# A change to a kernel

A Trainium2 kernel in Tile. Each change is traced through the code before it is run; then its result is given, and at the end why.

## The inputs

From the reference program:

~~~python
D_MODEL = 1024
BATCH = 1
SEQ = 256
DEPTH = 2
GRID_W = 64
CTX_LEN = 256
CONV_DIM = 512
CONV_WIDTH = 31
NA_HEADS = 8
NA_HEAD_DIM = 64
NA_DIM = NA_HEADS * NA_HEAD_DIM
NA_KH_MAX = 8
NA_KW = 16
C_HEADS = 16
C_KV_HEADS = 4
C_GROUP = C_HEADS // C_KV_HEADS
C_HEAD_DIM = 64
C_WINDOW = 128
C_BLOCK = 128
ROPE_BASE = 10000.0
N_GROUPS = 4
EXPERTS_PER_GROUP = 4
N_EXPERTS = N_GROUPS * EXPERTS_PER_GROUP
TOP_K = 2
D_EXPERT = 256
LN_EPS = 1e-5
NEG_INF = -1e30
kernel_name = 'hybrid_conv_natten_swa_hmoe_dit'
_drawn_inputs = setup_inputs
def setup_inputs(seed: int = 0) -> dict:
    key = jax.random.key(seed)
    ks = iter(jax.random.split(key, 32))
    f32 = jnp.float32
    n_even = (DEPTH + 1) // 2
    n_odd = DEPTH // 2
    beta = (8.0 * DEPTH) ** -0.25
    ab_cols = 2 * CONV_DIM + 3 * NA_DIM
    gqa_cols = (C_HEADS + 2 * C_KV_HEADS) * C_HEAD_DIM
    def nrm(shape, scale):
        return jax.random.normal(next(ks), shape, f32) * scale
    return {
        'x': nrm((BATCH, SEQ, D_MODEL), 1.0),
        'c': nrm((BATCH, D_MODEL), 1.0),
        'ctx': nrm((BATCH, CTX_LEN, D_MODEL), 1.0),
        'c_ctx': nrm((D_MODEL,), 1.0),
        'ada_w': nrm((DEPTH, D_MODEL, 6 * D_MODEL), 0.5 * D_MODEL ** -0.5),
        'ada_b': nrm((DEPTH, 6 * D_MODEL), 0.02),
        'ln_g': 1.0 + nrm((DEPTH, 2, D_MODEL), 0.02),
        'ln_b': nrm((DEPTH, 2, D_MODEL), 0.02),
        'ab_w_in': nrm((n_even, D_MODEL, ab_cols), D_MODEL ** -0.5),
        'ab_b_in': nrm((n_even, ab_cols), 0.02),
        'conv_w': nrm((n_even, CONV_WIDTH, CONV_DIM), CONV_WIDTH ** -0.5),
        'conv_b': nrm((n_even, CONV_DIM), 0.02),
        'conv_ln_g': 1.0 + nrm((n_even, CONV_DIM), 0.02),
        'conv_ln_b': nrm((n_even, CONV_DIM), 0.02),
        'na_rpb': nrm((n_even, NA_HEADS, 2 * NA_KH_MAX - 1, 2 * NA_KW - 1), 0.1),
        'ab_w_out': nrm((n_even, CONV_DIM + NA_DIM, D_MODEL), beta * (CONV_DIM + NA_DIM) ** -0.5),
        'ab_b_out': nrm((n_even, D_MODEL), 0.02),
        'gqa_w_in': nrm((n_odd, D_MODEL, gqa_cols), D_MODEL ** -0.5),
        'gqa_sink': nrm((n_odd, C_HEADS), 0.5),
        'gqa_w_out': nrm((n_odd, C_HEADS * C_HEAD_DIM, D_MODEL), beta * (C_HEADS * C_HEAD_DIM) ** -0.5),
        'router_group': nrm((DEPTH, D_MODEL, N_GROUPS), D_MODEL ** -0.5),
        'router_expert': nrm((DEPTH, D_MODEL, N_EXPERTS), D_MODEL ** -0.5),
        'exp_w_gate': nrm((DEPTH, N_EXPERTS, D_MODEL, D_EXPERT), D_MODEL ** -0.5),
        'exp_w_up': nrm((DEPTH, N_EXPERTS, D_MODEL, D_EXPERT), D_MODEL ** -0.5),
        'exp_w_down': nrm((DEPTH, N_EXPERTS, D_EXPERT, D_MODEL), beta * D_EXPERT ** -0.5),
    }
def setup_inputs(seed=0):
    import zlib
    import numpy as np
    out = dict(_drawn_inputs(seed))
    spreads = {}
    factors = {'ctx': 5.114,
     'ada_b': 6.403,
     'ab_b_in': 8.0,
     'conv_b': 8.0,
     'conv_ln_g': 52.905,
     'conv_ln_b': 51.701,
     'na_rpb': 64.0,
     'ab_b_out': 8.0,
     'gqa_sink': 64.0}
    for name, (base, spread) in spreads.items():
        noise = np.random.default_rng([zlib.crc32(name.encode()), seed]).standard_normal(out[name].shape)
        drawn = base * np.exp(spread * noise) if base else spread * noise
        out[name] = jnp.asarray(drawn.astype(out[name].dtype))
    for name, factor in factors.items():
        out[name] = (out[name] * factor).astype(out[name].dtype)
    return out
~~~

## The kernel

This version passes the check below. Parts that the changes do not touch are left out, as marked.

~~~python
from contextlib import ExitStack, contextmanager
from itertools import chain
import numpy as np
import concourse.bass as bass
import concourse.bacc as bacc
import concourse.tile as tile
from concourse import mybir
from concourse.bass_utils import run_bass_kernel_spmd
F32 = mybir.dt.float32
F32R = mybir.dt.float32r
BF = mybir.dt.bfloat16
I32 = mybir.dt.int32
AF = mybir.ActivationFunctionType
OP = mybir.AluOpType
# ... lines 15 to 40 left out
TAIL0 = 2
# ... lines 42 to 59 left out
    after = {}
# ... lines 61 to 102 left out
def plan1():
# ... lines 104 to 110 left out
    at = {}
    for x, c in ORDER1:
        at[x, c] = n
# ... lines 114 to 124 left out
    for u, e in enumerate(map(experts, UNITS)):
# ... lines 126 to 130 left out
        for f in range(2):
            lo = ("DVE", .6) if u == N - 1 else ("POOL", 1.25)
# ... lines 133 to 169 left out
    at = {}
    for x, c in ORDER0:
        at[x, c] = n
# ... lines 173 to 217 left out
class Kern:
    def __init__(self, ctx, tc, d, out):
        self.tc, self.nc, self.d, self.out = tc, tc.nc, d, out
        self.C = ctx.enter_context(tc.tile_pool(name="consts", bufs=1))
# ... lines 222 to 230 left out
        self.tiles = {}
        self.issued = 0
        self.after = {}
# ... lines 234 to 237 left out
        self.wq = []
        self.limit = 1 << 30
        self.W = None
# ... lines 241 to 250 left out
        self.W = old
# ... lines 252 to 292 left out
    def take(self, i=None):
        t, self.held = self.tiles.pop(min(self.tiles) if i is None else i)
        return t
    def release(self, held=None):
        held = held or self.held
        if self.lent or held[0] is self.raw:
            self.free.append(held)
        self.pump()
    def part(self, name):
        self.turn[name] ^= 1
        return self.wsp.tile([128, 2048], F32R, name=f"{name}{self.turn[name]}")
    def split(self, pool=False, n=1, bufs=None, low=False):
        w = self.take()
        h, l = bufs or (self.part("wh"), self.part("wl"))
        for i in range(n):
            s = slice(i * 2048 // n, (i + 1) * 2048 // n)
            if pool:
                self.nc.gpsimd.tensor_scalar(h[:, s], w[:, s], 1.0, 0.0, op0=OP.mult, op1=OP.add)
            else:
                self.nc.scalar.copy(h[:, s], w[:, s])
            (self.nc.gpsimd if pool or low else self.nc.vector).tensor_tensor(l[:, s], w[:, s], h[:, s].bitcast(F32), op=OP.subtract)
        self.release()
        return h, l
    def split_steps(self, n):
        w, held = self.take(), self.held
# ... lines 318 to 336 left out
    def pv(self):
        return self.ps.tile([128, 512], F32, name="pv", bufs=1)
    def aux(self):
        return self.ps.tile([128, 512], F32, name="aux", bufs=1)
# ... lines 341 to 344 left out
    def rowload(self, pool, name, src, n, bufs=1):
# ... lines 346 to 348 left out
    def load_consts(self):
# ... lines 350 to 358 left out
        self.ident = self.cb[:, C_ID:C_ID + 128]
# ... lines 360 to 366 left out
        self.rout = P.tile([128, 2, 8, 32], F32, name="rout")
# ... lines 368 to 453 left out
        self.nc.scalar.activation(self.C.tile([128, 1], F32, name="tab"), self.ident[:, 0:1], f)
    def transposes(self, src, k0, p=None):
        p = self.tp() if p is None else p
        for k in range(4):
            self.nc.tensor.transpose(p[:, k * 128:(k + 1) * 128], src[:, (k0 + k) * 128:(k0 + k + 1) * 128], self.ident)
        return p
    def hl_from(self, h, l, src, bias=None):
        if bias is None:
            self.nc.scalar.copy(h, src)
            self.nc.vector.tensor_tensor(l, src, h.bitcast(F32), op=OP.subtract)
        else:
            self.nc.scalar.activation(h, src, AF.Identity, bias=bias)
            self.nc.vector.scalar_tensor_tensor(l, src, bias, h.bitcast(F32), op0=OP.add, op1=OP.subtract)
    def inproj0(self, M, bo):
        nc, d, W = self.nc, self.d, self.W
# ... lines 469 to 485 left out
        w, held = self.take(), self.held
        nxt = self.part("wh"), self.part("wl")
        def cut(i):
            s = slice(i * 512, i * 512 + 512)
            nc.scalar.copy(nxt[0][:, s], w[:, s])
            nc.gpsimd.tensor_tensor(nxt[1][:, s], w[:, s], nxt[0][:, s].bitcast(F32), op=OP.subtract)
        lo = None
        for kt in range(8):
# ... lines 494 to 499 left out
            nc.scalar.copy(uh[:, kt], u)
            if lo:
                lo()
            lo = lambda kt=kt, u=u: nc.vector.tensor_tensor(ul[:, kt], u, uh[:, kt].bitcast(F32), op=OP.subtract)
        lo()
        self.release(held)
# ... lines 506 to 509 left out
        def conv(i):
# ... lines 511 to 516 left out
            for t in range(31):
                self.bgq.append(lambda t=t: tap(t))
# ... lines 519 to 533 left out
        parts = [nxt, self.split()]
        for c in range(8):
# ... lines 536 to 541 left out
            if c == 0:
# ... lines 543 to 546 left out
                nc.scalar.dma_start(self.rout, d["rout"])
# ... lines 548 to 552 left out
            parts.append(self.split())
            self.bg(TAPS_IN[c])
        pv = [self.mm() for _ in range(4)]
        for half in range(2):
            w = parts[8 + half]
            for t in range(4):
                for k in range(4):
                    kt = half * 4 + k
                    sl, ts = slice(k * 512, k * 512 + 512), slice(t * 128, t * 128 + 128)
                    self.mm3(pv[t], (uh[:, kt, ts], ul[:, kt, ts]), (w[0][:, sl], w[1][:, sl]), kt == 0, kt == 7)
            self.ada(ADA_IN[8 + half])
            self.bg(TAPS_IN[8 + half])
        for t in range(4):
            nc.scalar.copy(v[:, t, :], pv[t])
        return qT, kT, v, acc
    def attend(self, jobs, scores, vap, out, pa=None, sinks=None, hook=None):
        nc, W = self.nc, self.W
        S, P, T, R = {}, {}, {}, {}
# ... lines 571 to 573 left out
        def exps(i):
# ... lines 575 to 580 left out
            P[i] = pa[i % 4] if pa else W.tile([128, 512], F32, name="pexp", bufs=5)
# ... lines 582 to 591 left out
        def flip(i):
# ... lines 593 to 595 left out
            for k in range(nk // 128):
                nc.tensor.transpose(t[:, k * 128:(k + 1) * 128], p[:, k * 128:(k + 1) * 128], self.ident)
            T[i] = W.tile([128, 512], F32, name="pT", bufs=4)
            nc.scalar.copy(T[i][:, :nk], t[:, :nk])
        def pv(j):
            nk = jobs[j][2]
            po = self.pv()
            for k in range(nk // 128):
                for s in range(2):
                    nc.tensor.matmul(po[64 * s:64 * s + 64, :128], vap(jobs[j + s], k),
                                     T[j + s][:, k * 128:(k + 1) * 128], start=(k == 0),
                                     stop=(k == nk // 128 - 1), skip_group_check=True)
            del T[j], T[j + 1]
            return lambda: out(jobs[j], po)
        for i in range(n + 5):
# ... lines 611 to 621 left out
            if i % 2 and 0 <= i - 5 < n:
                done = pv(i - 5)
# ... lines 624 to 627 left out
    def attn0(self, M, bo, qT, kT, v, acc):
        nc, d, W = self.nc, self.d, self.W
# ... lines 630 to 634 left out
        def load_rp():
            hp = len(rp)
            rp.append(ra[:, hp % 2])
# ... lines 638 to 665 left out
        def hook(i):
            if i in WO_AT0:
                wo.append(self.split_steps(8))
# ... lines 669 to 675 left out
            if i > 32:
                banks.append(self.mm())
                nc.scalar.copy(banks[-1], bo[:, 0:512])
# ... lines 679 to 683 left out
        def cstats(t):
            p = self.tp()
            for i in range(4):
                nc.tensor.transpose(p[:, i * 128:(i + 1) * 128], acc[:, i, t // 2, t % 2 * 128:t % 2 * 128 + 128],
                                    self.ident)
# ... lines 689 to 691 left out
            nc.scalar.copy(cn[t], p)
            nc.vector.bn_stats(cst[:, t], p)
            nc.vector.bn_aggr(cmv[:, t], cst[:, t])
        def conv_ln():
# ... lines 696 to 704 left out
            for i in range(4):
                p = self.tp()
                for t in range(4):
                    nc.tensor.transpose(p[:, t * 128:(t + 1) * 128], cn[t][:, i * 128:(i + 1) * 128], self.ident)
# ... lines 709 to 712 left out
        for t in range(4):
            self.bgq.append(lambda t=t: cstats(t))
# ... lines 715 to 718 left out
    def outproj(self, l, cath, catl, tiles, order, base, hook=None, bias=None, banks=None):
        nc, T = self.nc, len(tiles)
        st, ends = {}, {}
        def bank(h):
            p = self.mm()
            if bias is not None:
                nc.scalar.copy(p, bias[:, h * 512:h * 512 + 512])
# ... lines 726 to 759 left out
        for n, g in enumerate(order[:2]):
            w = self.wq.pop(0)
# ... lines 762 to 768 left out
            if n == 0:
                self.wq.append(self.split())
                self.wq.append(self.split(bufs=[self.area(i, [2048], F32R) for i in ((0, 1) if l else (0, 2))], low=l == 0))
        name = {x: f"{x}{i}" for x, i in self.turn.items()}
        if l == 0:
            *steps, td, lg = self.tokens(tiles)
        else:
            self.lend_parts(len(self.stream), *(f"{x}{i ^ 1}" for x, i in self.turn.items()))
# ... lines 777 to 779 left out
        w = self.wq
        self.wq = []
# ... lines 782 to 814 left out
        if l:
            assert self.issued == self.at1[LENT1]
            self.free.append((self.hl, "H1", self.issued + 1))
# ... lines 818 to 823 left out
        parts = [*name.values(), *(f"{x}{i}" for x, i in self.turn.items())]
# ... lines 825 to 844 left out
    def logits(self, p, w, x):
        for kt in range(8):
            j = 32 * (kt % 4)
            self.nc.tensor.matmul(p[j:j + 32, :x(kt).shape[1]], w[:, kt], x(kt), start=(kt < 4), stop=(kt > 3),
                                  skip_group_check=True)
    def four(self, p):
        return p[:, 128:256].rearrange("p (j n) -> p n j", j=4)[:, 0:20]
    def tokens1(self):
        nc, W, P = self.nc, self.W, self.nc.gpsimd
        gb = self.affine(1)
        lg = self.C.tile([128, 2, 20], F32, name="lg")
        R = W.tile([128, 512], F32, name="pexp", bufs=5)
        R, self.lgt = R[:, :256].rearrange("p (k n) -> p k n", k=8), R[:, 256:].rearrange("p (t n) -> p t n", t=2)
        nc.vector.tensor_tensor(R, self.rout[:, 1], gb[:, 0, :, 1:2].to_broadcast([128, 8, 32]), op=OP.mult)
        td = [[], []]
        q = self.pv()
        self.logits(q, self.rout[:, 1], lambda kt: gb[:, 1, kt, 1:2])
# ... lines 862 to 868 left out
        def token(E, t, h):
            n = self.nt(2 + t)
            s = slice(h * 512, h * 512 + 512)
            x[t, h] = self.C.tile([128, 512], F32, name=("rope", "ada4")[h]) if t else W.tile([128, 512], F32, name="pexp", bufs=5)
# ... lines 873 to 879 left out
        def whole(t):
            nc.vector.tensor_scalar(lT[t], q[t][:, :128], cv, None, op0=OP.add)
            nc.tensor.transpose(q[t][:, 128:256], lT[t], self.ident)
# ... lines 883 to 885 left out
        def high(t, h):
            s = slice(h * 512, h * 512 + 512)
            nc.scalar.copy(td[0][t][:, s], x[t, h])
        def low(t, h):
            s = slice(h * 512, h * 512 + 512)
            nc.vector.tensor_tensor(td[1][t][:, s], x[t, h], td[0][t][:, s].bitcast(F32), op=OP.subtract)
        def first():
            p = turn(0)
            for h in range(2):
                nc.scalar.copy(x[0][h], p[h])
            for h in range(2):
                list(token(P, 0, h))
            q.append(self.pv())
            logits(0)
            self.m5p = [self.row_mod(self.mm(), 4, 2, 1, h) for h in range(2)]
        def second():
# ... lines 902 to 909 left out
            for h in range(2):
                nc.scalar.copy(x[1][h], p[h])
# ... lines 912 to 916 left out
            q.append(self.aux())
# ... lines 918 to 927 left out
        return first, second, td, lg
    def rows_1(self):
        nc, P = self.nc, self.nc.gpsimd
        self.gb1 = self.area(4, [2, 1024])
        for i, name in enumerate(("ln_g", "ln_b")):
# ... lines 933 to 935 left out
        for h in range(2):
            s = slice(h * 512, h * 512 + 512)
            x = self.W.tile([128, 512], F32, name="pexp", bufs=5)
# ... lines 939 to 942 left out
    def tokens(self, tiles):
        nc, C = self.nc, self.C
# ... lines 945 to 947 left out
        tT = self.part("wh").bitcast(F32).rearrange("p (a k n) -> p a k n", a=2, k=8)
        td = self.dram.tile([T * 128, 1024], F32, name="td")
        tr = self.part("wl").bitcast(F32).rearrange("p (a n) -> p a n", a=2)
# ... lines 951 to 964 left out
        def back(t):
            x = tT[:, t % 2]
            p = self.pv()
            self.logits(p, self.rout[:, l], lambda kt: x[:, kt])
            yield
            lT = self.W.tile([128, 512], F32, name="pT", bufs=4)[:, :128]
            nc.scalar.copy(lT, p[:, :128])
            q = [self.mm(), self.mm()]
            for h in range(2):
                for k in range(4):
                    nc.tensor.transpose(q[h][:, k * 128:(k + 1) * 128], x[:, 4 * h + k], self.ident)
                if h == 0:
                    nc.tensor.transpose(p[:, 128:256], lT, self.ident)
            tt = tr[:, t % 2]
            def copies():
                nc.scalar.copy(tt[:, 0:512], q[0])
                (nc.scalar.copy if t > 1 else nc.vector.tensor_copy)(tt[:, 512:1024], q[1])
# ... lines 982 to 1019 left out
    def front(self, lg, O, M, T):
        nc, V, tl = self.nc, self.nc.vector, self.small
        pr = self.pv()
        nc.tensor.matmul(pr[:, :T * 16], self.tri, M.rearrange("p t e -> p (t e)"), start=True, stop=False,
                         skip_group_check=True)
        for t in range(T - 1):
            n = T - 1 - t
            nc.tensor.matmul(pr[:, (t + 1) * 16:T * 16].rearrange("p (t e) -> p t e", e=16), self.ones,
                             M[:, t:t + 1, :].to_broadcast([128, n, 16]), start=False, stop=(t == T - 2),
                             skip_group_check=True)
        for t in range(T):
            nc.tensor.matmul(pr[:, 128:144], self.ones, M[:, t], start=(t == 0), stop=(t == T - 1),
                             skip_group_check=True)
        R = pr[:, :T * 16].rearrange("p (t e) -> p t e", e=16)
        def weights():
# ... lines 1035 to 1038 left out
            V.tensor_tensor(dg, g4, gm[:, :, None].to_broadcast([128, T, 4]), op=OP.subtract)
# ... lines 1040 to 1044 left out
            V.tensor_tensor(ew, el[:, 1], el[:, 0], op=OP.subtract)
# ... lines 1046 to 1049 left out
            wt = tl("wt", [2, T])
            V.scalar_tensor_tensor(wt[:, 0], ew, 1.0, gp, op0=OP.add, op1=OP.mult)
            V.reciprocal(wt[:, 0], wt[:, 0])
            V.tensor_tensor(wt[:, 1], wt[:, 0], ew, op=OP.mult)
            yield wt
        weights = weights()
        return R, pr[:, 128:144], lambda: next(weights)
    def rank_key(self, pcnt, R, M, T, tl, key0):
# ... lines 1058 to 1066 left out
        V.tensor_tensor(c2, by(key, 0), by(key, 1), op=OP.is_gt)
        V.reduce_sum(posn, c2, axis=AX.X)
        V.tensor_tensor(c2, by(posn, 0), by(e16, 1), op=OP.is_equal)
        V.tensor_tensor(c2, c2, by(e16, 0), op=OP.mult)
        V.reduce_sum(perm, c2, axis=AX.X)
        V.tensor_copy(pi, perm)
        def room(tab):
# ... lines 1074 to 1079 left out
            V.tensor_tensor(left, cnt, left, op=OP.subtract)
# ... lines 1081 to 1089 left out
    def route(self, lg):
        nc, W, C, V = self.nc, self.W, self.C, self.nc.vector
# ... lines 1092 to 1100 left out
        rt = dict(idx=idx, dst=dst, O=O, cs=tl("cs", [E]))
# ... lines 1102 to 1105 left out
        def make(s, mask, n):
            for k in range(2):
                nc.scalar.mul(B[:, k, 0, :, :n], mask[:, k], cb[:, C_PID:C_PID + 1])
                V.tensor_tensor(B[:, k, 1, :, :n], mask[:, k], tau[:, :, None].to_broadcast([128, T, n]), op=OP.mult)
                nc.scalar.copy(B[:, k, 3, :, :n], mask[:, k])
                if k:
                    nc.scalar.copy(B[:, k, 2, :, :n], mask[:, k])
# ... lines 1113 to 1128 left out
        def late():
# ... lines 1130 to 1157 left out
            rt["wt"] = weights()
# ... lines 1159 to 1177 left out
    def gate_up(self, p, x, w, k):
        n = len(w)
        for kt in (2 * k, 2 * k + 1):
            for j, w_j in enumerate(w):
                r = slice(128 // n * j, 128 // n * (j + 1))
                self.nc.tensor.matmul(p[r], x(kt)[:, r], w_j[:, kt % 4 * 512:kt % 4 * 512 + 512], start=(kt == 0),
                                      stop=(kt == 7), skip_group_check=True)
    def h_t(self, h, p):
        for k in range(2):
            self.nc.tensor.transpose(p[:, k * 128:(k + 1) * 128], h[:, k * 128:(k + 1) * 128], self.ident)
        yield
        hT = self.W.tile([128, 2, 128], F32, name="hT", bufs=2)
        self.nc.scalar.copy(hT, p[:, :256].rearrange("p (k s) -> p k s", k=2))
        yield hT
    def down(self, p, hT, w, f):
        n = len(w)
        for k in range(2):
            o = k * 1024 + f * 512
            for j, w_j in enumerate(w):
                s = slice(128 // n * j, 128 // n * (j + 1))
                self.nc.tensor.matmul(p[s], hT[:, k, s], w_j[:, o:o + 512], start=(k == 0), stop=(k == 1),
                                      skip_group_check=True)
    def moe(self, td, rt, m5base, m5rows, consts):
        nc, W, V = self.nc, self.W, self.nc.vector
        S, N = 512, len(UNITS0)
# ... lines 1203 to 1206 left out
        def chunks(d, u, c):
            e = UNITS0[u]
            for x in experts(e):
                if (x, c) not in d:
                    d[x, c] = self.take(self.at0[x, c]), self.held
            w = [d[x, c][0] for x in e]
            def give():
                for x in experts(e):
                    if last(x)(u):
                        self.release(d.pop((x, c))[1])
# ... lines 1217 to 1223 left out
        def tr(u, h):
# ... lines 1225 to 1228 left out
            (V.tensor_copy if h else nc.scalar.copy)(X[u][:, 4 * h:4 * h + 4], p)
            yield
        def mm(u, k):
            if k == 0:
                P[u] = self.pv() if u % 2 else self.aux()
# ... lines 1234 to 1246 left out
                hT[u] = x
                yield
        def rows(u):
            ys[u] = m5rows(rt["cs"][:, u:u + 1], self.last[u][0] if u in self.last else None)
            yield
        def down(u, f):
            w, give = chunks(dw, u, 2)
            p = self.mm()
            self.down(p, hT[u], w, f)
            if f:
                give()
            yield
            if u == N - 1:
                end.append(p)
                if f == 0:
                    yield
                    return
                self.first = [self.mm() for h in range(2)]
                for i in range(TAIL0 - 1):
                    self.comb(0, i, self.first)
                self.overflow(4, S, td, rt, m5rows)
                self.join_first(0, rt["wt"], False)
                self.join_first(1, rt["wt"], True)
            for f, p in enumerate(end) if u == N - 1 else ((f, p),):
                s = slice(f * 512, f * 512 + 512)
                V.tensor_tensor(ys[u][:, s], p, ys[u][:, s], op=OP.mult)
            yield
        def scatter(u):
            self.scatter(yd, ys.pop(u), rt["dst"][:, u:u + 1], S, st)
            yield
        def turn(u):
            (b, held), o = self.borrow(), W.tile([128, 2, 4, 128], F32, name="rgb")
            self.last[u] = b[:, :1024], b[:, 1024:1536], held
            slot, mask = rt["last"]
            w = self.C.tile([128, 2, 4], F32, name="wlast")
            V.tensor_tensor(w, rt["wt"], mask[:, :, :, u], op=OP.mult)
            for k in range(2):
                for t in range(4):
                    i = V.tensor_scalar(o[:, k, t], self.cb[:, C_IOTA:C_IOTA + 128], slot[:, k, t:t + 1], w[:, k, t:t + 1],
# ... lines 1286 to 1291 stand in the diff
                self.limit = self.end0
                self.pump()
            yield
            p = self.mm()
            for t in range(4):
                for k in range(2):
                    nc.tensor.matmul(p[:, t * 128:t * 128 + 128], o[:, k, t], self.ident, start=(k == 0), stop=(k == 1),
                                     skip_group_check=True)
            yield
            nc.scalar.copy(self.last[u][1], p)
            yield
        def loads(t):
            self.join_load(yd, t)
            if t in (1, 3):
                self.limit = self.end0 + (2 if t > 1 else 1)
                self.pump()
# ... lines 1308 to 1330 left out
    def scatter(self, yd, y, dst, S, st=None):
        i = self.nc.gpsimd.indirect_dma_start(out=yd[:, :], out_offset=bass.IndirectOffsetOnAxis(ap=dst, axis=0),
                                              in_=y, in_offset=None, bounds_check=2 * S - 1, oob_is_err=False)
        if st is not None:
            for o in st:
                self.tc.declare_no_dep(i.ins, o.ins, reason="rows of other tokens")
            st.append(i)
    def overflow(self, T, S, td, rt, m5rows):
        nc, tc, W, V = self.nc, self.tc, self.W, self.nc.vector
        some = nc.values_load(rt["xi"][0:1, 16:17], min_val=0, max_val=16 * T)
        with tc.If(some > 0):
            for e in range(16):
                n = nc.values_load(rt["xi"][0:1, e:e + 1], min_val=0, max_val=T)
                with tc.If(n > 0):
                    ws = [r[0].tile([128, 2048], F32, name=r[1]) for r in self.free[:3]]
                    for i, w in enumerate(ws):
# ... lines 1347 to 1349 left out
                    wt = W.tile([128, 2, T], F32, name="ovw")
                    V.tensor_tensor(wt, rt["wt"], rt["O"][:, :, :, e], op=OP.mult)
                    V.tensor_tensor(wt[:, 0], wt[:, 0], wt[:, 1], op=OP.add)
                    with tc.For_i(0, n, 1):
                        V.tensor_scalar(ov, ov, -128.0, None, op0=OP.add)
                        p = self.pv()
# ... lines 1356 to 1364 left out
                        for h in range(2):
                            nc.scalar.copy(x[:, 4 * h:4 * h + 4], self.transposes(xg, 4 * h).rearrange("p (k s) -> p k s", k=4))
                        V.tensor_scalar(f[:, 0], f[:, 0], 256.0, None, op0=OP.is_ge)
                        p = self.aux()
# ... lines 1369 to 1373 left out
                        *_, hT = self.h_t(sl, self.pv())
# ... lines 1375 to 1382 left out
                        for t in range(T):
                            V.tensor_scalar(c[:, 0, t], self.cb[:, C_IOTA:C_IOTA + 128], ov[:, t:t + 1], wt[:, 0, t:t + 1],
                                            op0=OP.is_equal, op1=OP.mult)
                            nc.tensor.transpose(p[:, t * 128:t * 128 + 128], c[:, 0, t], self.ident)
                        nc.scalar.copy(c[:, 1], p.rearrange("p (t n) -> p t n", t=T))
# ... lines 1388 to 1394 left out
        W, V = self.W, self.nc.vector
# ... lines 1396 to 1403 left out
    def route1(self, lg, m5):
        nc, W, V = self.nc, self.W, self.nc.vector
# ... lines 1406 to 1410 left out
        for h in range(2):
            nc.scalar.copy(m5[:, h * 512:h * 512 + 512], self.m5p[h])
        tw = tl("tw", [T, 16, 2])
        nc.gpsimd.tensor_copy(tw[:, :, :, 0], cb[:, C_TOK:C_TOK + 2][:, :, None].to_broadcast([128, T, 16]))
        def onehot(a, b):
            G = self.C.tile([128, T, 256], F32R, name="rout")
# ... lines 1417 to 1457 left out
        V.tensor_tensor(pg, pos.rearrange("p k t -> p (k t)")[:, :, None].to_broadcast([128, 2 * T, 4]),
                        cb[:, C_G4:C_G4 + 4][:, None].to_broadcast([128, 2 * T, 4]), op=OP.subtract)
        def slots(g):
            return onehot(*([pg[:, k * T + t, g:g + 1] for t in range(T)] for k in range(2)))
        wt = weights()
        V.tensor_tensor(tmp[:, 0], is_p, wt[:, :, :, None].to_broadcast([128, 2, T, 16]), op=OP.mult)
        V.tensor_tensor(tw[:, :, :, 1], tmp[:, 0, 0], tmp[:, 0, 1], op=OP.add)
        tb = tl("tb", [len(UNITS), 2])
        rt = dict(slots=slots, O=O, tok=tb[:, :, 0], w=tb[:, :, 1], wt=wt)
        def table(G, u):
            p = self.tp()
            n, o = len(UNITS[u]), 128 * (u % 2)
            for j, e in enumerate(UNITS[u]):
                r = slice(128 // n * j, 128 // n * (j + 1))
                for t in range(T):
                    nc.tensor.matmul(p[r, 0:2], G[:, t, o + r.start:o + r.stop].bitcast(F32), tw[:, t, e], start=(t == 0),
                                     stop=(t == T - 1), skip_group_check=True)
            return p
        def copy(p, u):
            V.tensor_copy(tb[:, u], p[:, 0:2])
        def rest():
            rt["Rs"], rt["xi"] = room(cb[:, C_TAB + 16:C_TAB + 32])
        rt.update(table=table, copy=copy, rest=rest)
# ... lines 1481 to 1487 left out
    def moe1(self, td, route, m5):
        nc, W, V = self.nc, self.W, self.nc.vector
        iota = self.cb[:, C_IOTA + 1:C_IOTA + 257]
        acc = [[self.mm() for f in range(2)] for t in range(2)]
        X = [self.hl.tile([128, 8, 256], F32, name="H0")]
        N = len(UNITS)
        G = {0: next(route)}
        def rows(g, kt):
            n = min(256, 128 * (N - 2 * g))
            p = self.fetch(td, G[g], kt, n)
            if (g, kt) == (1, 0):
                X.append(self.hl.tile([128, 8, 256], F32, name="H1"))
            yield
            (nc.vector.tensor_copy if kt % 2 and g else nc.scalar.copy)(X[g % 2][:, kt, :n], p)
# ... lines 1502 to 1505 left out
        rt = next(route)
        self.table(AF.Silu)
        P, gu, hs, hT, dw, Cs, ys, gb = {}, {}, {}, {}, {}, {}, {}, []
        def mm(u, k):
            e = experts(UNITS[u])
            if k == 0:
                P[u] = self.aux()
            if k % 2 == 0:
                gu[u] = {x: (self.take(self.at1[x, k // 2]), self.held) for x in e}
            o = 128 * (u % 2)
            self.gate_up(P[u], lambda kt: X[u // 2 % 2][:, kt, o:o + 128], [gu[u][x][0] for x in UNITS[u]], k)
            if k % 2:
                for _, held in gu.pop(u).values():
                    self.release(held)
            yield
        def act(u):
            sl = W.tile([128, 256], F32, name="sl", bufs=2)
            nc.scalar.activation(sl, P[u][:, 0:256], AF.Silu)
            if u == N - 1:
                assert self.issued == len(self.stream)
                r = self.free.pop(0)
                gb.append(r[0].tile([128, 2, 1024], F32, name=r[1]))
                for i, name in enumerate(("ln_g", "ln_b")):
# ... lines 1529 to 1535 left out
        def h_t(u):
            for x in self.h_t(hs.pop(u), self.pv()):
# ... lines 1538 to 1540 left out
            Cs[u] = W.tile([128, 256], F32R, name="C", bufs=2)
            V.tensor_scalar(Cs[u], iota, rt["tok"][:, u:u + 1], None, op0=OP.is_equal)
            yield
        def down(u, f):
            if f == 0:
                dw[u] = {x: (self.take(self.at1[x, 2]), self.held) for x in experts(UNITS[u])}
            p = self.aux() if (u, f) == (N - 1, 1) else self.pv()
            self.down(p, hT[u], [dw[u][x][0] for x in UNITS[u]], f)
            if f:
                for _, held in dw.pop(u).values():
                    self.release(held)
# ... lines 1552 to 1556 left out
            hi = W.tile([128, 512], F32R, name="yh", bufs=2)
            nc.scalar.copy(hi, y)
            yield
            lo = W.tile([128, 512], F32R, name="yl", bufs=2)
            (V if u == N - 1 else nc.gpsimd).tensor_tensor(lo, y, hi.bitcast(F32), op=OP.subtract)
            ys[u, f] = hi, lo
            yield
        def comb(u, f):
            for i, y in enumerate(ys[u, f]):
                for t in range(2):
                    nc.tensor.matmul(acc[t][f], Cs[u][:, t * 128:t * 128 + 128], y, start=False,
                                     stop=(u == N - 1 and i == 1), skip_group_check=True)
            del ys[u, f]
            yield
# ... lines 1571 to 1573 left out
        def table(u):
            p = rt["table"](G[u // 2], u)
            yield
            rt["copy"](p, u)
# ... lines 1578 to 1591 left out
        kinds = dict(mm=mm, act=act, hT=h_t, C=onehot, down=down, comb=comb, slots=slots, table=table, rows=rows, rest=rest,
# ... lines 1593 to 1601 left out
    def overflow1(self, td, rt, m5, acc, end):
        nc, tc, W, V = self.nc, self.tc, self.W, self.nc.vector
        T = 2
        iota = self.cb[:, C_IOTA:C_IOTA + 256]
        some = nc.values_load(rt["xi"][0:1, 16:17], min_val=0, max_val=32)
        with tc.If(some > 0):
            for e in range(16):
                n = nc.values_load(rt["xi"][0:1, e:e + 1], min_val=0, max_val=2)
                with tc.If(n > 0):
                    ws = [r[0].tile([128, 2048], F32, name=r[1]) for r in self.free[:3]]
                    for i, w in enumerate(ws):
# ... lines 1613 to 1618 left out
                    V.tensor_tensor(we[:, :, 1], rt["O"][:, 0, :, e], rt["wt"][:, 0], op=OP.mult)
                    V.tensor_tensor(wk, rt["O"][:, 1, :, e], rt["wt"][:, 1], op=OP.mult)
                    V.tensor_tensor(we[:, :, 1], we[:, :, 1], wk, op=OP.add)
                    with tc.For_i(0, n, 1):
                        V.tensor_scalar(ov, ov, -128.0, None, op0=OP.add)
                        G = self.C.tile([128, T, 256], F32R, name="rout")
                        for t in range(T):
                            V.tensor_scalar(G[:, t, :128], iota[:, :128], ov[:, t:t + 1], None, op0=OP.is_equal)
                        X = self.hl.tile([128, 8, 256], F32, name="H0")
                        for kt in range(8):
                            (nc.scalar.copy if kt % 2 else V.tensor_copy)(X[:, kt, :128], self.fetch(td, G, kt, 128))
                        tb = self.pv()
# ... lines 1631 to 1634 left out
                        p = self.aux()
# ... lines 1636 to 1641 left out
                        *_, h = self.h_t(sl, self.pv())
                        C = W.tile([128, 256], F32R, name="C", bufs=2).bitcast(F32)
                        V.tensor_scalar(C, self.cb[:, C_IOTA + 1:C_IOTA + 257], tw[:, 0:1], None, op0=OP.is_equal)
                        for f in range(2):
# ... lines 1646 to 1651 left out
                            for t in range(T):
                                nc.tensor.matmul(acc[t][f], C[:, t * 128:t * 128 + 128], y, start=False, stop=True,
                                                 skip_group_check=True)
            end()
    def resid(self, l, tiles):
        nc = self.nc
        x = {}
        def load(h):
            x[h] = self.W.tile([128, 2, 512], F32, name="rgb")
            for i, name in enumerate(("ln_g", "ln_b")):
                a = self.d[name][l, 0, h * 512:h * 512 + 512]
                (nc.scalar if h else nc.gpsimd).dma_start(x[h][:, i], bass.AP(tensor=a.tensor, offset=a.offset, ap=[[0, 128], [1, 512]]))
        def step(h, row, first):
            if first:
# ... lines 1666 to 1670 left out
        for h in range(2):
            o += [lambda h=h, i=i, row=r: step(h, row, i == 0) for i, (_, r, _) in enumerate(tiles)]
            if h == 0:
                o.append(lambda: load(1))
        return o
    def join_load(self, yd, t):
        if t == 0:
            self.zs = {}
        self.zs[t] = z, _ = self.borrow()
        v = yd.rearrange("(k s) n -> s k n", k=2)
        for k in range(2):
            self.nc.sync.dma_start(z[:, k * 1024:(k + 1) * 1024], v[t * 128:(t + 1) * 128, k])
    def join_first(self, t, wt, pool):
        n, z, w = self.nt(t), self.zs[t][0][:, 0:1024], wt[:, 0, t:t + 1]
        if pool:
            self.nc.gpsimd.tensor_scalar(z, z, w, 0.0, op0=OP.mult, op1=OP.add)
            self.nc.gpsimd.tensor_tensor(n, n, z, op=OP.add)
        else:
            self.nc.vector.scalar_tensor_tensor(n, z, w, n, op0=OP.mult, op1=OP.add)
# ... lines 1690 to 1701 stand in the diff
        snk = self.rowload(C, "snk", self.d["sink"], 16)
        yield
        sng = C.tile([128, 16], F32, name="sng")
        nc.vector.tensor_scalar(sng, snk, -1.0, None, op0=OP.mult)
        mk = [C.tile([128, 128], BF, name=f"mk{i}") for i in range(2)]
        idb = C.tile([128, 128], BF, name="idb")
        nc.vector.tensor_copy(idb, self.ident)
        for i, o in enumerate((C_MA, C_MB)):
            nc.vector.tensor_copy(mk[i], self.cb[:, o:o + 128])
        self.sink = snk, sng, mk, idb
        yield
    def affine1(self):
        nc = self.nc
        self.gbu = gb = self.C.tile([128, 2, 8, 2], F32, name="gbt")
        for i in range(2):
            v = self.lnc[:, 0, 1, i]
            nc.vector.tensor_tensor(gb[:, i], self.mods[1][:, 1], v[:, :, None].to_broadcast([128, 8, 2]), op=OP.mult)
        nc.vector.tensor_tensor(gb[:, 1], gb[:, 1], self.mods[1][:, 0], op=OP.add)
    def u1(self, wt):
        nc, W = self.nc, self.W
# ... lines 1722 to 1737 left out
        def half(t, h):
            c, ts = t // 2, slice(t * 128, t * 128 + 128)
            p = self.transposes(self.nt(t), 4 * h)
            f = W.tile([128, 512], F32, name="pT", bufs=4).rearrange("p (k n) -> p k n", k=4)
            for k in range(4):
                kt = 4 * h + k
                q, a, b = p[:, k * 128:(k + 1) * 128], gb[:, 0, kt, c:c + 1], gb[:, 1, kt, c:c + 1]
                if t == 3 and h:
                    nc.vector.tensor_scalar(f[:, k], q, a, b, op0=OP.mult, op1=OP.add)
                else:
                    nc.scalar.activation(f[:, k], q, AF.Identity, bias=b, scale=a)
            yield
            hi = self.uh[h][:, :, ts]
            if t > 1:
                nc.gpsimd.tensor_scalar(hi, f, 1.0, 0.0, op0=OP.mult, op1=OP.add)
            else:
                nc.scalar.copy(hi, f)
            yield
            nc.vector.tensor_tensor(self.ul[h][:, :, ts], f, hi.bitcast(F32), op=OP.subtract)
# ... lines 1757 to 1774 stand in the diff
            next(a)
            if t < 3:
                rs = sums(t + 1)
            next(a)
            if t < 3:
# ... lines 1780 to 1791 stand in the diff
                next(b)
            if t:
                yield t - 1
        for *_, held in self.last.values():
            self.release(held)
        yield 3
        for held in self.held1:
            self.release(held)
    def inproj1(self, u1):
        nc, W, d = self.nc, self.W, self.d
        cos, sin = self.rope[:, 0], self.rope[:, 1]
        rpm = self.cb[:, C_RPM:C_RPM + 128]
        lat = slice(256, 512)
        v = self.area(4, [4, 256])
        def rope(dst, src, t2=None):
# ... lines 1807 to 1814 left out
        w = self.wq.pop(0)
        for t in u1:
# ... lines 1817 to 1823 left out
            nc.scalar.copy(v[:, t, :], p[:, :256])
# ... lines 1825 to 1831 left out
        def k_finish(i, s):
            r = W.tile([128, 512], F32, name="pT", bufs=4)[:, :256]
            list(rope(r, s[:, 256:512]))
            for gl in range(2):
                g = 2 * i + gl
                q, o = slice(64 * gl, 64 * gl + 64), slice(64 - 64 * gl, 128 - 64 * gl)
                for src, ks in ((s[q, 0:256], slice(0, 256)), (r[q], lat)):
                    nc.scalar.copy(kh[q, g, ks], src)
                    nc.scalar.copy(kh[o, g, ks], src)
                    for dst in (q, o):
                        nc.vector.tensor_tensor(kl[dst, g, ks], src, kh[q, g, ks].bitcast(F32), op=OP.subtract)
        def q_finish(i, s, r=None, t2=None):
            r = W.tile([128, 512], F32, name="pT", bufs=4)[:, :256] if r is None else r
            yield from rope(r, s, t2)
            for e in range(2):
                nc.scalar.copy(q2[i // 4][64 * e:64 * e + 64, i % 4, e], r[64 * e:64 * e + 64])
            yield
            for e in range(2):
                q, o = slice(64 * e, 64 * e + 64), slice(64 - 64 * e, 128 - 64 * e)
                z = q2[i // 4][:, i % 4, e]
                nc.vector.tensor_tensor(z[o], r[q], z[q].bitcast(F32), op=OP.subtract)
# ... lines 1853 to 1856 left out
        nxt = self.wq.pop(0)
        self.table(AF.Exp)
        steps = []
        for h in range(2):
            hs = slice(h * 512, h * 512 + 512)
            gb = self.nt(h).rearrange("p (i n) -> p i n", i=2)
            for i, name in enumerate(("ln_g", "ln_b")):
                a = d[name][0, 1, hs]
                nc.scalar.dma_start(gb[:, i], bass.AP(tensor=a.tensor, offset=a.offset, ap=[[0, 128], [1, 512]]))
            steps.append(lambda gb=gb: nc.gpsimd.tensor_scalar(gb, gb, ALPHA, 0.0, op0=OP.mult, op1=OP.add))
            for row in (2, 3):
                n = self.nt(row)[:, hs]
                for x, op in ((gb[:, 0], OP.mult), (gb[:, 1], OP.add)):
                    steps.append(lambda n=n, x=x, op=op: nc.gpsimd.tensor_tensor(n, n, x, op=op))
        pend, ends = None, []
        for c in range(5):
            w = nxt
            if c < 4:
                nxt = self.split(n=4)
            for e in range(2):
                i = 2 * (c - 1) + e
                p = proj(w, e * 128, slice(0, 512) if c == 0 else lat)
                if c < 4:
                    s = W.tile([128, 512], F32, name="pexp", bufs=5)
# ... lines 1881 to 1897 left out
                else:
                    ends.append(q_finish(i, s, r, t2))
        assert not steps
        return q2, kh, kl, v, chain(*ends)
    def attn1(self, q2, kh, kl, v, ends, m2):
        nc, W, d = self.nc, self.W, self.d
# ... lines 1904 to 1907 left out
        def scores(j):
# ... lines 1909 to 1912 left out
            nc.tensor.matmul(p, q, kh[:, g], start=True, stop=False, skip_group_check=True)
            nc.tensor.matmul(p, q, kl[:, g], start=False, stop=False, skip_group_check=True)
            o = 384 if qt == 0 else 256
            nc.tensor.matmul(p[:, o:o + 128], idb, mk[qt], start=False, stop=True, skip_group_check=True)
# ... lines 1917 to 1925 left out
        def hook(i):
# ... lines 1927 to 1930 left out
            if i in WO_AT:
                wo.append(self.split_steps(8))
# ... lines 1933 to 1936 left out
            if i >= 22:
                self.ada_flush()
                g, r = self.rows1
                for o, a, j, k in ((m2, 3, 0, 22), (g, 4, 0, 26), (r, 3, 2, 30)):
                    if i in (k, k + 2):
                        self.bcast_mod(o, a, j, 1, self.aux, 1.0 if o is g else None, [(i - k) // 2])
# ... lines 1943 to 1975 left out
    def mix1(self):
        nc, V = self.nc, self.nc.vector
        with self.phase("m1a"):
            a = self.inproj1(self.u1(self.rts[0]["wt"]))
# ... lines 1980 to 1991 left out
    def run(self):
# ... lines 1993 to 1996 left out
        def exp0(base):
# ... lines 1998 to 2002 left out
            for e, c in ORDER0:
                self.at0[e, c] = base + len(o)
                o.append(chunk(e, c))
            return o
        def exp1(base):
# ... lines 2008 to 2012 left out
            for e, c in ORDER1:
                self.at1[e, c] = base + len(o)
                o.append(chunk(e, c))
# ... lines 2016 to 2018 left out
        for i in range(10):
            st += ada[na:na + ADA_IN[i]]
            if i < 8:
                st.append(d["w0"][i + 2])
            na += ADA_IN[i]
        wo = [d["wo0"][i] for i in (1, 0, 2, 3)]
        for i in range(32):
            if i in WO_AT0:
                st.append(wo.pop(0))
# ... lines 2028 to 2035 left out
        for i, n in enumerate(ADA_IN1):
# ... lines 2037 to 2039 left out
        for i in range(32):
            if i in WO_AT:
                st.append(wo.pop(0))
# ... lines 2043 to 2055 left out
        with self.phase("e0") as W:
# ... lines 2057 to 2062 left out
            for h in range(2):
                a, b = (self.ident[:, r:r + 1] for r in (32 * (2 + h), 32 * (2 + h) + 1))
                nc.gpsimd.tensor_copy(one[:, h:h + 1], a)
                nc.gpsimd.tensor_tensor(one[:, 2 + h:3 + h], b, a, op=OP.subtract)
            def m5base(i):
# ... lines 2068 to 2071 left out
                nc.scalar.copy(o[:, h * 512:(h + 1) * 512], p)
# ... lines 2073 to 2079 left out
            w, held = self.take(), self.held
            b = [self.borrow(F32R, False) for _ in range(2)]
            (hi, lo), self.held1 = (t for t, _ in b), [r for _, r in b]
            nc.scalar.copy(hi, w)
            def split():
                nc.gpsimd.tensor_tensor(lo, w, hi.bitcast(F32), op=OP.subtract)
                self.release(held)
            self.wq, self.split1 = [(hi, lo)], split
            self.recall()
        with self.mixer():
            td, lg = self.mix1()
            with self.phase("e1") as W:
# ... lines 2092 to 2105 left out
                def centre(t, f):
                    s = slice(f * 512, f * 512 + 512)
                    V.scalar_tensor_tensor(self.nt(2 + t)[:, s], acc[t][f], mv[:, t, 0:1], gb[:, 0, s], op0=OP.subtract, op1=OP.mult)
# ... lines 2109 to 2131 left out
def _const_blob():
# ... lines 2133 to 2136 left out
    part = (i // 32) * 32 + (i % 32 + 16) % 32
    c[part, C_RPM + i] = 1.0
# ... lines 2139 to 2152 left out
    for l, o in enumerate((C_KEY, C_KEY1)):
# ... lines 2154 to 2157 left out
    for u, e in enumerate(UNITS):
# ... lines 2159 to 2162 left out
    for u, e in reversed(list(enumerate(UNITS0))):
        for j, x in reversed(list(enumerate(e))):
# ... lines 2165 to 2188 left out
def kernel(**inputs):
    a = {k: np.asarray(v) for k, v in inputs.items()}
# ... lines 2191 to 2200 left out
    rout = np.concatenate([a["router_group"], a["router_expert"], np.zeros((2, 1024, 12), f)], 2)
    gu = np.concatenate([a["exp_w_gate"], a["exp_w_up"]], 3).reshape(2, 16, 8, 128, 512).transpose(0, 1, 3, 2, 4)
    dn = a["exp_w_down"].reshape(2, 16, 2, 128, 1024).transpose(0, 1, 3, 2, 4)
    ins = dict(
# ... lines 2205 to 2207 left out
        rpb=_rpb_tiles(a["na_rpb"][0]), rout=rout.reshape(2, 8, 128, 32).transpose(2, 0, 1, 3),
# ... lines 2209 to 2213 left out
    ins = {k: np.ascontiguousarray(v, dtype=f) for k, v in ins.items()}
    nc = bacc.Bacc("TRN2", target_bir_lowering=False, num_devices=1)
    d = {k: nc.dram_tensor(k, v.shape, F32, kind="ExternalInput").ap() for k, v in ins.items()}
# ... lines 2217 to 2220 left out
~~~

## The check

Each version is built for the chip and then run in the instruction-level simulator with its race detector on. The run must end, and the outputs must be finite and agree with the reference within bounds. A version can fail by a data race, a semaphore race, a deadlock, NaN or inf, wrong values, a read of memory that it has not written, or a refusal by the build. The simulator fills memory that was never written with NaN and refuses most reads of bytes that still belong to an earlier tile. Tile gives a tile its slot at its first write; tiles of one tag take their slots in the order in which the code first writes them, while other ready work may be reordered; a deadlock over slots is found when the kernel is built.

## Change 1, to the kernel above

~~~diff
--- before.py
+++ after.py
@@ -1286,6 +1286,7 @@
                                         op0=OP.is_equal, op1=OP.mult)
             if u == N - 2:
                 self.affine1()
+                self.join_weights(rt["wt"])
             if u == N - 1:
                 for k in range(1, 3):
                     self.after[self.end0 - k] = i.ins.name
@@ -1690,12 +1691,24 @@
     def comb(self, t, i, p):
         y, c, _ = list(self.last.values())[i]
         for h in range(2):
-            self.nc.tensor.matmul(p[h], c[:, t * 128:t * 128 + 128], y[:, h * 512:h * 512 + 512], start=(i == 0),
-                                  stop=(i == TAIL0 - 1), skip_group_check=True)
+            self.nc.tensor.matmul(p[h], c[:, t * 128:t * 128 + 128], y[:, h * 512:h * 512 + 512],
+                                  start=(i == 0 and t not in self.joins), stop=(i == TAIL0 - 1), skip_group_check=True)
         return p
+    def join_weights(self, wt):
+        d = self.C.tile([128, 4, 128], F32, name="rout")
+        self.joins = {1: ((1, d[:, 2]),)}
+        for t, js in self.joins.items():
+            for k, x in js:
+                self.nc.vector.tensor_scalar(x, self.ident, wt[:, k, t:t + 1], None, op0=OP.mult)
+    def join(self, t, p):
+        for i, (k, x) in enumerate(self.joins[t]):
+            for h in range(2):
+                o = k * 1024 + h * 512
+                self.nc.tensor.matmul(p[h], x, self.zs[t][0][:, o:o + 512], start=(i == 0), stop=False, skip_group_check=True)
     def join_second(self, t, wt):
         n, (z, held) = self.nt(t), self.zs.pop(t)
-        self.nc.vector.scalar_tensor_tensor(n, z[:, 1024:2048], wt[:, 1, t:t + 1], n, op0=OP.mult, op1=OP.add)
+        if t not in self.joins:
+            self.nc.vector.scalar_tensor_tensor(n, z[:, 1024:2048], wt[:, 1, t:t + 1], n, op0=OP.mult, op1=OP.add)
         self.release(held)
     def attn1_consts(self):
         nc, C = self.nc, self.C
@@ -1757,18 +1770,23 @@
             yield
         def comb(t, p):
             ps[t] = p
+            if t in self.joins:
+                self.join(t, p)
             for i in range(TAIL0):
                 self.comb(t, i, p)
         ps = {0: self.comb(0, TAIL0 - 1, self.first)}
         comb(1, [self.mm(), self.mm()])
-        comb(2, [self.pv(), self.aux()])
         self.join_second(0, wt)
+        w, held = self.take(), self.held
+        lo, hi = self.part("wh"), self.part("wl")
+        nc.scalar.copy(hi, w)
         norm(0, sums(0))
-        self.join_second(1, wt)
         self.split1()
         for t in range(2, 4):
             self.join_first(t, wt, True)
-        self.wq.append(self.split(pool=True))
+        nc.gpsimd.tensor_tensor(lo, w, hi.bitcast(F32), op=OP.subtract)
+        self.release(held)
+        self.wq.append((hi, lo))
         lo = []
         for t in range(4):
             a, b = half(t, 0), half(t, 1)
@@ -1780,12 +1798,15 @@
                 norm(t + 1, rs)
             if t:
                 next(lo.pop())
-            if t < 2:
-                self.join_second(t + 2, wt)
             next(b)
             next(b)
             if t == 0:
+                comb(2, [self.pv(), self.aux()])
+                self.join_second(1, wt)
+            if t == 1:
                 comb(3, [self.mm(), self.mm()])
+                self.join_second(2, wt)
+                self.join_second(3, wt)
             next(a)
             lo.append(b)
             if t == 3:
~~~

### Trace

1. Inventory, in diff order.
- `turn(u)` at `u == N - 2` calls `self.join_weights(rt["wt"])`.
- `comb` sets `start` only if `t not in self.joins`.
- `join_weights` makes `self.C.tile([128, 4, 128], F32, name="rout")`. It sets `self.joins = {1: ((1, d[:, 2]),)}` and writes `d[:, 2]` on VectorE.
- `join` issues fp32 matmuls of `d[:, 2]` against `self.zs[t][0]`, columns 1024 to 2047, into `p[0]` and `p[1]`.
- `join_second` skips its VectorE addition when t is in `joins`, and still releases.
- In `u1`, `comb(2, ...)` moves to the end of trip 0. `join_second(1)` moves there too, and `join_second(2)` and `(3)` go to the end of trip 1.
- The pooled `split` is opened out: ScalarE copy into `hi`, GpSimd subtraction into `lo`, on tags `wh*` and `wl*` with their roles swapped.

2. New operands. `wt[:, k, t:t + 1]` with k=1, t=1 is a [128,1] fp32 pointer scalar. `self.ident` is 128 columns wide and `d[:, 2]` is [128,128]. The result is diag(wt[:,1,1]), which is symmetric, so its use as the stationary operand scales each token row. The moving operand is 512 fp32 columns of SBUF and the output is one 2 KiB bank. Each is legal for its engine, and `d[:, 2]` is the only block read as well as written.

3. PSUM flags for t=1. `join` runs i=0 with `start=True` on both banks. `comb(1, 0, p)` then has `start=(True and False)=False`, and `comb(1, 1, p)` has False with `stop=True`. Per bank that is one clear, then two additions. The Trainium skill's PSUM page says a first_mm clears the bits of the bank in the written quadrants and later matmuls without it accumulate. The group is complete.

For t=0, the first call comes from `down` at `u == N - 1`, where `self.joins` must exist. `turn(N - 2)` must set it before that. The schedule of kinds is left out, but `self.last` of the first turned unit is needed by this call, so that turn comes first.

4. Does the second split keep its pairing? The names are swapped: `lo` is the `wh` part and `hi` is the `wl` part, both [128,2048] F32R. `wq.append((hi, lo))` hands over high first, as `split` did. The later `lo = []` rebinds the name after its last use. The subtraction reads `w` and `hi` before `self.release(held)`. The take now precedes the release in `split1`, so its chunk must already have been issued. `loads` sets the limit to `self.end0 + 2` at t=3, which allows a second chunk past `end0`, but `pump` itself is left out.

5. Banks for the moved combinations. `comb(2)` takes `pv` and `aux` at the end of trip 0. `sums(2)` is called in trip 1, so `ps[2]` exists by then. `comb(3)` runs at the end of trip 1 and `sums(3)` in trip 2. The two `mm` banks it takes follow the uses of `self.first` by `sums(0)`. No order is inverted here.

6. The residual rows, trip by trip.
- Trip 0: `rs = sums(1)`, `norm(1, rs)`, then at the end `join_second(1)`, whose addition is skipped because 1 is in `joins`. The contribution came through PSUM.
- Trip 1: `rs = sums(2)`, `norm(2, rs)`, and only at the end `self.join_second(2, wt)`. Since 2 is not in `joins`, it executes `scalar_tensor_tensor(n, z[:, 1024:2048], wt[:, 1, 2:3], n, ...)` on rows that have been normalised.
- Trip 2: `half(2, 0)` transposes those rows.
The previous code ran `join_second(t + 2)` at t=0, before `sums(2)`. The bodies of `sums` and `norm` are left out, but their names and the residual role of `nt(2)` put this addition on the wrong side of the normalisation. Token tile 3 is added at the end of trip 1, before `sums(3)`, and is correct. Tile 2 would yield wrong finite values if the kernel runs.

7. Who owns the bytes under the new `rout` tile? `self.C` is `tile_pool(name="consts", bufs=1)`, so the tag `rout` has one slot. `load_consts` makes `self.rout = P.tile([128, 2, 8, 32], F32, name="rout")`, 512 fp32 or 2048 bytes per partition, the same size as [128,4,128]. The binding of `P` there is left out. Later code reuses this tag as `self.C.tile([128, T, 256], F32R, name="rout")`, also 2048 bytes, in `onehot`, just as `token` reuses the constants `rope` and `ada4` from `self.C`. This points to `P` being `self.C`.

8. Is the first `rout` tile finished when `d[:, 2]` is first written? It is filled by `nc.scalar.dma_start(self.rout, d["rout"])` in `inproj0`. Layer 0 reads it by `self.rout[:, l]` in `back`. Layer 1 reads it in `tokens1`: `nc.vector.tensor_tensor(R, self.rout[:, 1], ...)` and `self.logits(q, self.rout[:, 1], ...)`. `tokens1` belongs to layer 1's tokens, after `inproj1`. The printed `onehot` of `route1` comes after those reads, so the passing version could let the tile go there. The new tile is written in layer 0's `moe`, ahead of them.

9. Following the slot. The first tile is released only after all its accessors, the `tokens1` reads included. The write of `d[:, 2]` waits for that release. `join(1, p)` reads `d[:, 2]`, `norm(1)` and `half(1, ...)` follow from its result, and `inproj1`, attention and `outproj` of layer 1 follow from them. Queue order holds as well: the VectorE `tensor_tensor` reading `self.rout[:, 1]` stands behind the VectorE write of `d` and behind layer 1's work. The release needs `tokens1`, and `tokens1` needs the write that awaits the release. With `bufs=1` there is no second slot.

10. Weighing. The slot cycle in steps 8 and 9 is independent of data and is found while building, so it would be met before the late addition of step 6 could show in any number. The forecast is a deadlock over the `rout` slot. Its remaining uncertainty is the hidden binding of `P`; were that another pool, step 6 would give wrong values instead.

Verdict before the run: it deadlocks (chance of passing: 3 in 100).

### Result

The version deadlocked.

~~~text
DeadlockException: Deadlock detected!
Tile rout_3386 (needed by I-3387, InstTensorScalarPtr from kernel.py::1702) is waiting for a slot of tag 'rout' (without tag= or offset=, a tile's tag is its name) of pool 'consts' (bufs=1); all of that tag's slots are held by rout_96.
If the tiles on a line above must be live at the same time, raise bufs= for their tag or give some of them another tag.
  line 2239, in kernel: with tile.TileContext(nc) as tc, ExitStack() as ctx:
~~~

## Trying a fix

Steps 7 to 9 found it: rout_3386, first written by I-3387 in join_weights, waits for rout_96, the router weights tokens1 still reads, with bufs=1. Columns 1536 on of turn's borrowed tile are free until u1 ends. Step 6's late join_second(2, wt) needs moving too.

~~~diff
--- before.py
+++ after.py
@@ -1287,5 +1287,5 @@
             if u == N - 2:
                 self.affine1()
-                self.join_weights(rt["wt"])
+                self.join_weights(rt["wt"], b[:, 1536:1664])
             if u == N - 1:
                 for k in range(1, 3):
@@ -1695,7 +1695,6 @@
                                   start=(i == 0 and t not in self.joins), stop=(i == TAIL0 - 1), skip_group_check=True)
         return p
-    def join_weights(self, wt):
-        d = self.C.tile([128, 4, 128], F32, name="rout")
-        self.joins = {1: ((1, d[:, 2]),)}
+    def join_weights(self, wt, d):
+        self.joins = {1: ((1, d),)}
         for t, js in self.joins.items():
             for k, x in js:
@@ -1804,7 +1803,7 @@
                 comb(2, [self.pv(), self.aux()])
                 self.join_second(1, wt)
+                self.join_second(2, wt)
             if t == 1:
                 comb(3, [self.mm(), self.mm()])
-                self.join_second(2, wt)
                 self.join_second(3, wt)
             next(a)
~~~

The diagonal block needs no new tile: it lies beside the 1536 columns that last uses, and its holder is released only after the loop of u1, behind join. Tile 2 gets its second row before sums(2). Left-out lines of borrow and sums are the risk: the borrowed tile is now first written earlier, by VectorE, and the deadlock may have hidden a fault in the moved split or banks. A pass is likelier than not. Chance of passing: 77 in 100.

The patched version passed the check.

The run confirms that the check passes with the diagonal block in the borrowed tile and `join_second(2, wt)` at the end of trip 0; it was not run on a chip. The patch cures the fault for the check. It gives up the later place of that addition, and no run tested that hunk alone. That columns from 1536 on were free, and what `sums` reads, rested on left-out lines.

## Why change 1 failed

The deciding rule has two parts. By the check's description a tile gets its slot at its first write. Tile releases the slot only after every access of the tile that holds it, and the message names `rout_96` as that holder. The passing kernel also reuses the tag, in `onehot` of `route1`, but that call appears to come after the last read of `self.rout`. Before the change, nothing that `tokens1` depended on asked for that slot.

On a chip. The build stops while the instructions are being ordered, so no program exists and nothing reaches a chip.

The trace in hindsight. The forecast was right, and steps 8 and 9 decided it. The message settles the doubt in steps 7 and 10 about the hidden `P`, since it puts both tiles in pool `consts`. The order of `onehot` after `tokens1` rested on left-out lines, as did step 3 on the turn order, step 4 on `pump` and step 5 on the `mm` bank rotation. Step 6's second fault was never run alone and leans on the hidden bodies of `sums` and `norm`. The patched version does not have it: `join_second(2, wt)` now runs at the end of trip 0, before `sums(2)`.

To carry over. When a change borrows the tag of a long-lived tile in a bufs=1 pool, find the last access of the old tile, later layers included, and check that no access of the old tile depends on the new tile.
